# A change to a kernel

A Trainium2 kernel in raw Bass. Each change is traced through the code before it is run; then its result is given, and at the end why.

## The inputs

From the reference program:

~~~python
D_MODEL = 1024
BATCH = 1
SEQ = 256
DEPTH = 1
PLE_DIM = 256
NORM_EPS = 1e-6
NEG_INF = -1e30
N_BRANCH = 4
BRANCH_WIDTH = D_MODEL // 2
ATTN_BLOCK = 128
SWA_HEADS = 8
SWA_KV_HEADS = 2
SWA_HEAD_DIM = 64
SWA_WINDOW = 128
HGRN_HEADS = 4
HGRN_KEY_DIM = 128
HGRN_VAL_DIM = 128
HGRN_CHUNK = 32
HGRN_MIN_F = 1e-6
NSA_HEADS = 8
NSA_KV_HEADS = 2
NSA_HEAD_DIM = 64
NSA_CMP_LEN = 32
NSA_CMP_STRIDE = 16
NSA_CMP_HIDDEN = 256
NSA_SEL_LEN = 64
NSA_TOP_N = 16
NSA_WINDOW = 512
NSA_FORCE_SCORE = 1e6
SSM_HEADS = 8
SSM_HEAD_DIM = 64
SSM_GROUPS = 2
SSM_STATE = 64
SSM_CONV = 4
SSM_CHUNK = 64
SSM_INNER = SSM_HEADS * SSM_HEAD_DIM
SSM_CONV_DIM = SSM_INNER + 2 * SSM_GROUPS * SSM_STATE
MOE_GROUPS = 4
MOE_EXPERTS_PER_GROUP = 8
MOE_EXPERTS = MOE_GROUPS * MOE_EXPERTS_PER_GROUP
MOE_TOP_K = 2
MOE_FF = D_MODEL // 4
IN_WIDTH = sum(w for _, w in IN_SPLITS)
kernel_name = 'hybrid_parallel_swa_hgrn2_nsa_ssd_hmoe'
~~~

The reference program's inputs, by name, type and shape:

~~~text
x: float32 [1, 256, 1024]
p: float32 [1, 1, 256, 256]
w_in: float32 [1, 1024, 9504]
g_mix: float32 [1, 1024]
attn_sinks: float32 [1, 8]
hgrn_lower_bounds: float32 [1, 512]
hgrn_norm_g: float32 [1, 512]
nsa_pos_k: float32 [1, 32, 64]
nsa_pos_v: float32 [1, 32, 64]
nsa_cmp_w1_k: float32 [1, 2048, 256]
nsa_cmp_w2_k: float32 [1, 256, 64]
nsa_cmp_w1_v: float32 [1, 2048, 256]
nsa_cmp_w2_v: float32 [1, 256, 64]
ssm_conv_w: float32 [1, 4, 768]
ssm_conv_b: float32 [1, 768]
ssm_dt_bias: float32 [1, 8]
ssm_A_log: float32 [1, 8]
ssm_D: float32 [1, 8]
ssm_norm_g: float32 [1, 512]
w_branch: float32 [1, 4, 512, 1024]
w_out: float32 [1, 1024, 1024]
g_ffn: float32 [1, 1024]
w_router_grp: float32 [1, 1024, 4]
w_router_exp: float32 [1, 1024, 32]
w_exp_gate: float32 [1, 32, 1024, 256]
w_exp_up: float32 [1, 32, 1024, 256]
w_exp_down: float32 [1, 32, 256, 1024]
g_ple: float32 [1, 1024]
w_ple_gate: float32 [1, 1024, 1024]
w_ple_proj: float32 [1, 256, 1024]
g_final: float32 [1024]
~~~

## The kernel

This version passes the check below. Parts that the changes do not touch are left out, as marked.

~~~python
from contextlib import ExitStack
import concourse.bass as bass
import numpy as np
from concourse import mybir
F32 = mybir.dt.float32
ALU = mybir.AluOpType
ACT = mybir.ActivationFunctionType
X = mybir.AxisListType.X
P = 128
T = 256
QT = T // P
D = 1024
KD = D // P
HEADS, HD = 8, 64
CMP_LEN, CMP_STRIDE = 32, 16
N_CMP = (T - CMP_LEN) // CMP_STRIDE + 1
CMP_PAIRS = CMP_LEN // 2
# ... lines 18 to 23 stand in the diff
NEG = -1e30
GELU_A, GELU_B = 0.7978845608028654, 0.044715
# ... lines 26 to 38 stand in the diff
    i, j = np.arange(P)[:, None], np.arange(P)[None, :]
    c[:, C_ID:C_ID + P] = i == j
# ... lines 41 to 53 left out
    c[:, C_IOTA:C_BIAS] = np.arange(EXPERTS)[None, :]
    for h in range(HEADS):
        at = C_BIAS + h * 3 * P
# ... lines 57 to 62 stand in the diff
        self.sem, self.n = sem, 0
    def on(self, ins):
        ins.then_inc(self.sem, 1)
        self.n += 1
        return self.n
def hybrid_layer(nc, a):
    ctx = ExitStack()
    with ctx:
        def sb(name, n):
            return ctx.enter_context(nc.sbuf_tensor("s_" + name, [P, n], F32))
        def sem(name):
            return ctx.enter_context(nc.semaphore(name))
# ... lines 75 to 79 left out
        p_dram = a["p"][0, 0].rearrange("(q p) d -> p q d", p=P)
        ring = [sb(f"wslot{i}", SLOT) for i in range(SLOTS)]
# ... lines 82 to 88 stand in the diff
        q_swa, q_nsa = sb("q_swa", 1024), sb("q_nsa", 1024)
        kc_raw, vc_raw = sb("kc_raw", 512), sb("vc_raw", 512)
        gate_raw, dt_raw = sb("gate_raw", QT * 24), sb("dt_raw", QT * 8)
        z_seg = sb("z_seg", 1024)
        hq, hf, hi, hg = sb("hq", 1024), sb("hf", 1024), sb("hi", 1024), sb("hg", 1024)
# ... lines 94 to 99 stand in the diff
            v = small[:, so[0]:so[0] + n]
            so[0] += n
# ... lines 102 to 104 left out
        def wk(n, at=None):
# ... lines 106 to 111 left out
        ident = cst[:, C_ID:C_ID + P]
        tri64, blk64 = cst[:, C_TRI64:C_TRI64 + P], cst[:, C_BLK64:C_BLK64 + P]
        tri32 = cst[:, C_TRI32:C_TRI32 + P]
        cm32, cm64 = cst[:, C_CM32:C_CM32 + 4], cst[:, C_CM64:C_CM64 + 2]
        scan_keep = cst[:, C_SCAN:C_SCAN + T]
# ... lines 117 to 129 stand in the diff
        vcP = wk(480).rearrange("p (g l c) -> p g l c", g=2, l=CMP_PAIRS)
        hid = wk(256).rearrange("p (v h g c) -> p v h g c", v=2, h=2, g=2)
# ... lines 132 to 167 left out
        ps = ctx.enter_context(nc.psum_tensor("ps", [P, 8, 512], F32))
        ssq, ms, rms, rstd = sm(2), sm(2), sm(2), sm(2)
# ... lines 170 to 181 left out
        cdec = sm(16)
        sssq, sms, srms, srstd = sm(2), sm(2), sm(2), sm(2)
# ... lines 184 to 194 stand in the diff
        ld_x = [sem("ld_x0"), sem("ld_x1")]
        ld_moe, ld_p = sem("ld_moe"), sem("ld_p")
        ld_w = [sem(f"ld_w{i}") for i in range(SLOTS)]
        dve_step, act_step, pool_step = sem("dve_step"), sem("act_step"), sem("pool_step")
        ssq_done, ms_done, sqrt_done = sem("ssq_done"), sem("ms_done"), sem("sqrt_done")
        xn_done, xT_done, hT_done = sem("xn_done"), sem("xT_done"), sem("hT_done")
        vec_t, vec_ready, zeroed = sem("vec_t"), sem("vec_ready"), sem("zeroed")
        proj_done, seg_ready = sem("proj_done"), sem("seg_ready")
        scores_done, max_done, sink_ready = sem("scores_done"), sem("max_done"), sem("sink_ready")
        exp_done, prob_done = sem("exp_done"), sem("prob_done")
        pT_done, pT_copied, pv_done, y_copied = sem("pT_done"), sem("pT_copied"), sem("pv_done"), sem("y_copied")
        gate_tanh = sem("gate_tanh")
        cmp_in, cmp_hid, cmp_gel, cmp_tanh, cmp_hready = (
            sem("cmp_in"), sem("cmp_hid"), sem("cmp_gel"), sem("cmp_tanh"), sem("cmp_hready"))
        cmp_kv, cmp_kvc, cmp_sc, cmp_sub, cmp_exp, cmp_p, cmp_pT, cmp_pTc = (
            sem("cmp_kv"), sem("cmp_kvc"), sem("cmp_sc"), sem("cmp_sub"), sem("cmp_exp"), sem("cmp_p"),
            sem("cmp_pT"), sem("cmp_pTc"))
        h_arg, h_exp, h_f, h_log, hg_tanh = sem("h_arg"), sem("h_exp"), sem("h_f"), sem("h_log"), sem("hg_tanh")
        h_diff, h_e, h_ops = sem("h_diff"), sem("h_e"), sem("h_ops")
        h_A, h_Am, h_U, h_S, h_O, h_osb, h_iB, h_sq = (
            sem("h_A"), sem("h_Am"), sem("h_U"), sem("h_S"), sem("h_O"), sem("h_osb"), sem("h_iB"), sem("h_sq"))
        h_ms, h_rms, h_y, h_yT, h_yTc = sem("h_ms"), sem("h_rms"), sem("h_y"), sem("h_yT"), sem("h_yTc")
        dt_arg, dt_log, s_conv, s_tanh, s_silu = sem("dt_arg"), sem("dt_log"), sem("s_conv"), sem("s_tanh"), sem("s_silu")
        s_X, s_Xcopy, s_acs, s_dec, s_B, s_Larg, s_Lexp, s_L = (
            sem("s_X"), sem("s_Xcopy"), sem("s_acs"), sem("s_dec"), sem("s_B"), sem("s_Larg"), sem("s_Lexp"), sem("s_L"))
        s_Y, s_state, s_off, s_y, s_sq, s_ms, s_rms, s_n, s_yT, s_yTc = (
            sem("s_Y"), sem("s_state"), sem("s_off"), sem("s_y"), sem("s_sq"), sem("s_ms"), sem("s_rms"), sem("s_n"),
            sem("s_yT"), sem("s_yTc"))
# ... lines 223 to 230 stand in the diff
        def cols(c0, n):
            return [(0, KD * n, w_in[:, :, c0:c0 + n])]
        def pair_cols(c0):
            return [(g * HD, w_in[:, :, c0 + g * 256:c0 + (g + 1) * 256]) for g in range(2)]
        items = []
# ... lines 236 to 261 left out
        count = [0] * SLOTS
# ... lines 263 to 267 left out
        def arrived(eng, name):
            eng.wait_ge(ld_w[slot_of[name]], landed[name])
        GRP = []
        for half in range(2):
# ... lines 272 to 280 left out
        for half in range(2):
# ... lines 282 to 285 left out
        for nm in ("hi", "hg"):
            for q in range(2):
                GRP.append((nm, nm, 512, [("tokq", 0, 512, q)]))
        for k in range(3):
            GRP.append(("xbc", "xd", 776, [("feat", (2 * k + i) * P, P) for i in range(2)]))
# ... lines 291 to 303 stand in the diff
        gpen = rt[:, 104:112].rearrange("p (q n) -> p q n", q=2)
        iom = rt[:, 128:160]
        cand = rt[:, 160:224].rearrange("p (q n) -> p q n", q=2)
        vmask = rt[:, 224:288].rearrange("p (q n) -> p q n", q=2)
        oh1 = rt[:, 288:352].rearrange("p (q n) -> p q n", q=2)
        oh2 = rt[:, 352:416].rearrange("p (q n) -> p q n", q=2)
# ... lines 310 to 320 left out
        def _(sp):
            def load(i):
                name, parts, _, _ = items[i]
                if i >= SLOTS:
                    sp.wait_ge(items[i - SLOTS][2], items[i - SLOTS][3])
                for part in parts:
                    if part[0] in ("pairs", "plain"):
                        kind, width, (at, src) = part
                        wide = ring[i % SLOTS][:, 0:KD * width].rearrange("p (c n) -> p c n", c=KD)
                        if kind == "pairs":
                            for c in range(KD):
                                dst = wide[:, c, 0:512].rearrange("p (j h d) -> p j h d", j=4, h=2)[:, :, at // HD, :]
                                sp.dma_start(dst, src[:, c, :].rearrange("p (j d) -> p j d", j=4)).then_inc(ld_w[i % SLOTS], 16)
                        else:
                            sp.dma_start(wide[:, :, at:at + src.shape[2]], src).then_inc(ld_w[i % SLOTS], 16)
                        continue
                    at, n, src = part[:3]
                    p0 = part[3] if len(part) > 3 else 0
                    np_, c, w = src.shape
                    dst = ring[i % SLOTS][p0:p0 + np_, at:at + n].rearrange("p (c n) -> p c n", c=c)
                    sp.dma_start(dst, src).then_inc(ld_w[i % SLOTS], 16)
            def rows(at, src, n):
                sp.dma_start(vrows[at:at + n, :], src).then_inc(ld_vec, 16)
            for q in range(QT):
                sp.dma_start(xv[:, q, :], x_dram[:, q, :]).then_inc(ld_x[q], 16)
            sp.dma_start(cst[:, 0:C_BIAS], a["cst"][:, 0:C_BIAS]).then_inc(ld_cst, 16)
# ... lines 347 to 354 left out
            rows(V_PV, a["nsa_pos_v"][0].rearrange("(l m) d -> l (m d)", m=2), 16)
            load(0)
# ... lines 357 to 363 stand in the diff
                load(i)
            sp.wait_ge(s_yTc, 2)
# ... lines 366 to 400 stand in the diff
            sp.wait_ge(o_dma, 32)
        @block.tensor
        def _(pe):
            def mm(out, lhsT, rhs, start, stop):
                return pe.matmul(out, lhsT, rhs, start=start, stop=stop, skip_group_check=True)
            def norm_T(m):
                for k in range(4):
                    for i in range(2):
                        c = 2 * k + i
                        for q in range(QT):
                            pe.wait_ge(xn_done, 2 * m + q + 1)
                            src = xnv[:, q, c:D:KD] if m == 1 else xnv[:, q, c * P:(c + 1) * P]
# ... lines 413 to 416 left out
            pe.transpose(ps[:, 6, 0:V_ALL], vrows[0:V_ALL, :], ident[0:V_ALL, 0:V_ALL]).then_inc(vec_t, 1)
            norm_T(0)
            def project(g):
                name, it, width, parts = GRP[g]
                bank = g % 2
                arrived(pe, it)
                if g == 0:
                    pe.wait_ge(hT_done, 4)
# ... lines 425 to 427 left out
                at = 0
# ... lines 429 to 486 left out
            def compress_hidden():
                pe.wait_ge(cmp_in, 2)
                pe.wait_ge(y_copied, 2)
                for v, (it, src) in enumerate((("w1k", kcP), ("w1v", vcP))):
                    arrived(pe, it)
                    w = weights(it, CMP_PAIRS, 256)
                    for hc in range(2):
                        at = 256 + (v * 2 + hc) * 2 * N_CMP
# ... lines 495 to 638 left out
            def merge_gate(i):
                n, k = ORDER[i // 4], i % 4
                it = f"g{n}{k // 2}"
# ... lines 642 to 697 left out
            for q in range(QT):
                for dh in range(2):
                    arrived(pe, f"wo{dh}")
                    if q == 0 and dh == 0:
                        pe.wait_ge(u_done, 16)
                    w = weights(f"wo{dh}", KD, 512)
                    for c in range(KD):
                        last = mm(ps[:, 4 + 2 * q + dh, :], uT[:, c * T + q * P:c * T + (q + 1) * P], w[:, c, :],
# ... lines 706 to 712 stand in the diff
                for c in range(KD):
                    last = mm(ps[:, 4, 64 * q:64 * q + 36], hTv[:, c, q * P:(q + 1) * P], wrv[:, c, :], c == 0, c == KD - 1)
            last.then_inc(rt_done, 1)
            pe.wait_ge(ld_p, 16)
            for k in range(2):
                for q in range(QT):
# ... lines 719 to 770 stand in the diff
                    for c in range(2):
                        last = mm(ps[:, 4 + 2 * q + dh, :], pv_[:, c, q * P:(q + 1) * P], w[:, c, dh * 512:(dh + 1) * 512],
                                  c == 0, c == 1)
            last.then_inc(ple_p, 1)
            norm_T(2)
# ... lines 776 to 782 stand in the diff
                    last.then_inc(ple_g, 1)
        @block.scalar
        def _(act):
            cp, A = act.copy, act.activation
            def square_root(m):
                for q in range(QT):
                    if m == 0:
                        act.wait_ge(ld_x[q], 16)
# ... lines 791 to 797 stand in the diff
                for q in range(QT):
                    act.wait_ge(ms_done, 2 * m + q + 1)
                    act.sqrt(rms[:, q:q + 1], ms[:, q:q + 1]).then_inc(sqrt_done, 1)
            square_root(0)
            def evac(g):
# ... lines 803 to 805 left out
                if name in ("kv_swa", "kv_slc", "kv_win"):
# ... lines 807 to 810 left out
                    cp(t[:, 512:768], b[:, 256:512]).then_inc(seg_ready, 1)
# ... lines 812 to 819 left out
                dst = {0: q_swa[:, 0:512], 1: q_swa[:, 512:1024], 3: gate_raw[:, :], 4: z_seg[:, 0:512],
# ... lines 821 to 836 left out
            def y_tile(s):
                tile, _, closes = tile_of(s)
                if closes:
                    act.wait_ge(pv_done, s + 1)
                    dst = (yT_a if tile < 4 else yT_c)[:, (tile % 4) * T:(tile % 4 + 1) * T]
# ... lines 842 to 900 left out
            def ssd_exp(q):
                act.wait_ge(s_Larg, q + 1)
                for g in range(2):
                    for c in range(2):
                        t = S_CHUNK * (c + 1) - 1
                        src = ps[HD * g:HD * (g + 1), 4 + g, t:512:P]
# ... lines 907 to 909 left out
            for i in range(16):
# ... lines 911 to 927 left out
                if i == 7:
# ... lines 929 to 938 left out
                    A(sdec, sdec, ACT.Exp).then_inc(s_dec, 1)
# ... lines 940 to 957 left out
            A(gexp, gexp, ACT.Exp).then_inc(rt_exp, 1)
            act.wait_ge(rt_d, 1)
# ... lines 960 to 977 stand in the diff
                    act.wait_ge(ple_g, 2 * dh + q + 1)
                    A(gth[q][:, :], ps[:, 2 * q + dh, :], ACT.Tanh, scale=0.5).then_inc(ple_tanh, 1)
                if dh == 0:
# ... lines 981 to 983 left out
        def _(dve):
            step = Count(dve_step)
            def dep(ins):
                step.on(ins)
                dve.wait_ge(dve_step, step.n)
            tt, ts, stt, cp = dve.tensor_tensor, dve.tensor_scalar, dve.scalar_tensor_tensor, dve.tensor_copy
            def norm(m):
                for q in range(QT):
                    dve.wait_ge(ssq_done, 2 * m + q + 1)
                    ts(ms[:, q:q + 1], ssq[:, q:q + 1], 1.0 / D, EPS, ALU.mult, ALU.add).then_inc(ms_done, 1)
# ... lines 994 to 1006 stand in the diff
            dve.wait_ge(vec_t, 1)
            dep(cp(vec[:, :], ps[:, 6, 0:V_ALL]))
            to_hT(0, vec[:, V_GMIX:V_GMIX + 8])
            dve.wait_ge(ld_small, 16 * 4)
            dep(ts(nsinks, sinks, -1.0, None, ALU.mult))
            ts(vgh, vec[:, V_GH:V_GH + 4], 0.5, None, ALU.mult)
            def slot_max(s):
                _, _, _, j, br = SLOT_LIST[s]
                dve.wait_ge(scores_done, s + 1)
                if s == 0:
                    dve.wait_ge(ld_bias, 16)
# ... lines 1018 to 1069 left out
            def compress_max():
                dve.wait_ge(cmp_sc, 1)
                dep(tt(cs, ps[:, 7, 256:496].rearrange("p (h q c) -> p h q c", h=8, q=2), cbias, ALU.add))
                cv = cs.rearrange("p h q c -> p (h q) c")
                dep(dve.tensor_reduce(cmx, cv, X, ALU.max, negate=True))
                tt(cv, cv, cmx[:, :, None].to_broadcast([P, 16, N_CMP]), ALU.add).then_inc(cmp_sub, 1)
            def compress_norm():
                dve.wait_ge(cmp_exp, 1)
                dve.wait_ge(zeroed, 1)
                cv = cs.rearrange("p h q c -> p (h q) c")
# ... lines 1080 to 1136 left out
            def hgrn_ops(h):
# ... lines 1138 to 1146 left out
                half = lambda v: v.rearrange("p (c a) -> p c a", c=H_NC)[:, :, 0:H_CHUNK // 2]
# ... lines 1148 to 1283 left out
            for i in range(16):
# ... lines 1285 to 1296 left out
                if i == 5:
# ... lines 1298 to 1302 left out
                    ts(dtm, dtr, 0.0, None, ALU.max).then_inc(dt_arg, 1)
# ... lines 1304 to 1314 left out
                if i == 10:
                    ssd_y(1)
                    dve.wait_ge(s_sq, 2)
                    ts(sms, sssq, 1.0 / 512, EPS, ALU.mult, ALU.add).then_inc(s_ms, 1)
# ... lines 1319 to 1327 left out
            for n in range(4):
                dve.wait_ge(wo_done, n + 1)
# ... lines 1330 to 1338 stand in the diff
            L4, L32 = lv[:, :, 0:4], lv[:, :, 4:36]
            def b3(v, n):
                return v[:, :, None].to_broadcast([P, 2, n])
            def first_max(out, vals, top, n):
                dep(tt(cand[:, :, 0:n], vals, b3(top, n), ALU.is_equal))
# ... lines 1344 to 1352 left out
            dep(tt(v4, L32.rearrange("p q (g e) -> p q g e", g=GROUPS), goh[:, :, :, None].to_broadcast([P, 2, GROUPS, EPG]), ALU.mult))
            dep(tt(v4, v4, gpen[:, :, :, None].to_broadcast([P, 2, GROUPS, EPG]), ALU.add))
            dep(dve.tensor_reduce(m1, vmask, X, ALU.max))
            first_max(oh1, vmask, m1, EXPERTS)
            dep(stt(vmask, oh1, -3e30, vmask, ALU.mult, ALU.add))
# ... lines 1358 to 1363 stand in the diff
            dve.wait_ge(rt_e, 1)
            dep(ts(w1, e21, 1.0, None, ALU.add))
            dep(dve.reciprocal(w1, w1))
            dep(tt(w1, w1, gw, ALU.mult))
            dep(tt(w2, w1, e21, ALU.mult))
# ... lines 1369 to 1401 stand in the diff
            for dh in range(2):
                for q in range(QT):
                    dve.wait_ge(ple_tanh, 2 * dh + q + 1)
# ... lines 1405 to 1407 left out
                    stt(c, b, 0.5, c, ALU.mult, ALU.add).then_inc(x4_done, 1)
# ... lines 1409 to 1453 left out
~~~

## The check

Each version is built for the chip and then run in the instruction-level simulator with its race detector on. The run must end, and the outputs must be finite and agree with the reference within bounds. A version can fail by a data race, a semaphore race, a deadlock, NaN or inf, wrong values, a read of memory that it has not written, or a refusal by the build. The simulator fills memory that was never written with NaN and refuses most reads of bytes that still belong to an earlier tile.

## Change 1, to the kernel above

~~~diff
--- before.py
+++ after.py
@@ -18,6 +18,9 @@
 H_HEADS, H_CHUNK, H_NC = 4, 32, T // 32
 S_CHUNK = 64
 GROUPS, EXPERTS, FF = 4, 32, 256
+CAP = 32
+QUADS = EXPERTS // 4
+MAX_OVER = 2 * T // (CAP + 1)
 EPG = EXPERTS // GROUPS
 PLE = 256
 EPS = 1e-6
@@ -26,13 +29,15 @@
 SWA_Q, SWA_KV, H_Q, H_F, H_I, H_G, NSA_Q = 0, 512, 768, 1280, 1792, 2304, 2816
 NSA_KV, NSA_GATE, SSM_Z, SSM_X, SSM_DT, MERGE = 3328, 4096, 4120, 4632, 5400, 5408
 SLOTS = 3
+SLOT_E = 3 * KD * FF
 SLOT = KD * 776
 C_ID, C_TRI64, C_BLK64, C_TRI32 = 0, 128, 256, 384
 C_CM32, C_CM64, C_SCAN, C_CBIAS = 512, 516, 518, 774
 C_CVALID = C_CBIAS + HEADS * QT * N_CMP
 C_IOTA = C_CVALID + QT * N_CMP
 C_BIAS = C_IOTA + EXPERTS
-C_ALL = C_BIAS + HEADS * 3 * P
+C_MOE = C_BIAS + HEADS * 3 * P
+C_ALL = C_MOE + 2 * P
 V_GMIX, V_GPLE, V_GH, V_GS, V_CB, V_CW, V_LB, V_PK, V_PV, V_ALL = 0, 8, 16, 20, 24, 30, 54, 58, 74, 90
 def shape_constants():
     c = np.zeros((P, C_ALL), np.float32)
@@ -57,6 +62,8 @@
         c[:, at:at + P] = np.where(j <= i, -slopes[h] * (i - j), NEG)
         c[:, at + P:at + 2 * P] = np.where(j > i, -slopes[h] * (i - j + P), NEG)
         c[:, at + 2 * P:at + 3 * P] = -slopes[h] * (i - j + P)
+    c[:, C_MOE:C_MOE + P] = i < j
+    c[:, C_MOE + P:C_ALL] = 1.0
     return c
 class Count:
     def __init__(self, sem):
@@ -82,7 +89,7 @@
         x = sb("x", QT * D)
         xn = sb("xn", QT * D)
         hT = sb("hT", KD * T)
-        cst = sb("cst", C_ALL)
+        cst = sb("cst", C_MOE)
         vrows = sb("vrows", P)
         vec = sb("vec", V_ALL)
         kv_swa, kv_slc, kv_win = sb("kv_swa", 768), sb("kv_slc", 768), sb("kv_win", 768)
@@ -94,6 +101,7 @@
         xbc = sb("xbc", 1536)
         yT_a, yT_c = sb("yT_a", 1024), sb("yT_c", 1024)
         small = sb("small", 512)
+        over = ctx.enter_context(nc.sbuf_tensor("s_over", [P, 16], mybir.dt.int32))
         work = sb("work", 8064)
         so = [0]
         def sm(n):
@@ -117,13 +125,13 @@
         cbias = cst[:, C_CBIAS:C_CVALID].rearrange("p (h q c) -> p h q c", h=HEADS, q=QT)
         cvalid = cst[:, C_CVALID:C_IOTA].rearrange("p (q c) -> p q c", q=QT)
         iota = cst[:, C_IOTA:C_BIAS]
-        bias = cst[:, C_BIAS:C_ALL].rearrange("p (g j b k) -> p g j b k", g=2, j=4, b=3)
+        bias = cst[:, C_BIAS:C_MOE].rearrange("p (g j b k) -> p g j b k", g=2, j=4, b=3)
         xv = x[:, :].rearrange("p (q d) -> p q d", q=QT)
         xnv = xn[:, :].rearrange("p (q d) -> p q d", q=QT)
         hTv = hT[:, :].rearrange("p (c t) -> p c t", c=KD)
         yT_b, yT_d = q_swa, q_nsa
         uT = cst[:, C_BIAS:C_BIAS + KD * T]
-        spare = cst[:, C_BIAS + KD * T:C_ALL]
+        spare = cst[:, C_BIAS + KD * T:C_MOE]
         sc = wk(768, 0).rearrange("p (u k) -> p u k", u=2)
         pT = wk(768).rearrange("p (u k) -> p u k", u=2)
         kcP = wk(480).rearrange("p (g l c) -> p g l c", g=2, l=CMP_PAIRS)
@@ -184,11 +192,18 @@
         assert so[0] <= 512, so[0]
         comb = z_seg[:, 0:QT * EXPERTS]
         wr = hq[:, 0:KD * 36]
-        actT = [hf[:, 0:512], hf[:, 512:1024]]
-        sil = [hi[:, 0:512], hi[:, 512:1024]]
+        gffn = hi[:, :]
+        ys = hi[:, :]
+        sil = [hf[:, 0:64], hf[:, 64:128]]
+        actT = [hf[:, 128:192], hf[:, 192:256]]
+        strict, ones = kv_slc[:, 0:P], kv_slc[:, P:2 * P]
+        gath = work[:, SLOT_E:SLOT_E + 1024].rearrange("p (c s) -> p c s", c=KD)
+        onehot = work[:, SLOT_E + 1024:SLOT_E + 1280]
+        onehot_w = work[:, SLOT_E + 1280:SLOT_E + 1536]
+        scat = work[:, SLOT_E + 1536:SLOT_E + 1792].rearrange("p (q t) -> p q t", q=QT)
+        f_sil, f_act = q_swa[:, 512:1024], q_nsa[:, 512:1024]
         rt = hg[:, :]
         gf = xbc[:, 0:1024]
-        gffn = z_seg[:, 64:72]
         pT_ple = q_nsa[:, 0:512]
         p_tok = q_swa[:, 0:512]
         ld_cmp, ld_vec, ld_cst, ld_bias, ld_small = sem("ld_cmp"), sem("ld_vec"), sem("ld_cst"), sem("ld_bias"), sem("ld_small")
@@ -223,8 +238,15 @@
         g_done, g_tanh, yp_done, u_done = sem("g_done"), sem("g_tanh"), sem("yp_done"), sem("u_done")
         wo_done, x2_done = sem("wo_done"), sem("x2_done")
         rt_done, rt_sub, rt_exp, rt_d, rt_e = sem("rt_done"), sem("rt_sub"), sem("rt_exp"), sem("rt_d"), sem("rt_e")
-        gu_done, silu_done, act_done, down_done, acc_free = (
-            sem("gu_done"), sem("silu_done"), sem("act_done"), sem("down_done"), sem("acc_free"))
+        gu_done, silu_done, act_done, down_done, sc_done, acc_done = (
+            sem("gu_done"), sem("silu_done"), sem("act_done"), sem("down_done"), sem("sc_done"), sem("acc_done"))
+        m_mask, m_pos, m_S, m_Sw, m_G, m_Gc, m_ST, m_STc, m_y = (
+            sem("m_mask"), sem("m_pos"), sem("m_S"), sem("m_Sw"), sem("m_G"), sem("m_Gc"), sem("m_ST"), sem("m_STc"),
+            sem("m_y"))
+        ld_e = [sem(f"ld_e{i}") for i in range(4)]
+        over_ready, ld_f, f_gu, f_silu, f_act_done, f_down, f_acc = (
+            sem("over_ready"), sem("ld_f"), sem("f_gu"), sem("f_silu"), sem("f_act"), sem("f_down"), sem("f_acc"))
+        x3_done = sem("x3_done")
         ple_T, ple_Tc, ple_p, ple_g, ple_tanh, x4_done = (
             sem("ple_T"), sem("ple_Tc"), sem("ple_p"), sem("ple_g"), sem("ple_tanh"), sem("x4_done"))
         out_done, o_dma = sem("out_done"), sem("o_dma")
@@ -291,13 +313,14 @@
         GRP.append(("dt", "xd", 776, [("tok", 768, 8)]))
         NG = len(GRP)
         assert NG == 24
-        def e_slot(e):
-            return (len(items) + e) % SLOTS
-        def e_landed(e):
-            return count[e_slot(e)] + 48 * (e // SLOTS + 1)
-        ple_slot = [e_slot(EXPERTS + k) for k in range(3)]
-        ple_landed = [e_landed(EXPERTS + k) - 32 for k in range(3)]
+        e_slot = [ring[(len(items) + k) % SLOTS] for k in range(SLOTS)] + [work]
         lg = rt[:, 0:72]
+        mask = rt[:, 416:480].rearrange("p (q n) -> p q n", q=2)
+        nmask = rt[:, 480:544].rearrange("p (q n) -> p q n", q=2)
+        posm = rt[:, 544:616].rearrange("p (q n) -> p q n", q=2)
+        comb_over = rt[:, 616:680].rearrange("p (q n) -> p q n", q=2)
+        cnt, isover, rank, over_f = rt[:, 680:712], rt[:, 712:744], rt[:, 744:776], rt[:, 776:792]
+        pick = q_swa[:, 512:512 + MAX_OVER * EXPERTS].rearrange("p (k e) -> p k e", k=MAX_OVER)
         gexp, gm, m1, m2, mn = rt[:, 72:80], rt[:, 80:82], rt[:, 82:84], rt[:, 84:86], rt[:, 86:88]
         gw, e21, w1, w2 = rt[:, 88:90], rt[:, 90:92], rt[:, 92:94], rt[:, 94:96]
         goh = rt[:, 96:104].rearrange("p (q n) -> p q n", q=2)
@@ -357,7 +380,7 @@
             for dst, src in ((sinks, "attn_sinks"), (alog, "ssm_A_log"), (dtb, "ssm_dt_bias"), (dskip, "ssm_D")):
                 sp.dma_start(dst, a[src][0].partition_broadcast(P)).then_inc(ld_small, 16)
             load(1)
-            sp.dma_start(cst[:, C_BIAS:C_ALL], a["cst"][:, C_BIAS:C_ALL]).then_inc(ld_bias, 16)
+            sp.dma_start(cst[:, C_BIAS:C_MOE], a["cst"][:, C_BIAS:C_MOE]).then_inc(ld_bias, 16)
             sp.dma_start(w2k, a["nsa_cmp_w2_k"][0].rearrange("(c p) d -> p c d", p=P)).then_inc(ld_cmp, 16)
             sp.dma_start(w2v, a["nsa_cmp_w2_v"][0].rearrange("(c p) d -> p c d", p=P)).then_inc(ld_cmp, 16)
             for i in range(2, len(items)):
@@ -366,35 +389,41 @@
             wrv = wr.rearrange("p (c n) -> p c n", c=KD)
             sp.dma_start(wrv[:, :, 0:GROUPS], a["w_router_grp"][0].rearrange("(p c) n -> p c n", c=KD)).then_inc(ld_moe, 16)
             sp.dma_start(wrv[:, :, GROUPS:36], a["w_router_exp"][0].rearrange("(p c) n -> p c n", c=KD)).then_inc(ld_moe, 16)
-            sp.dma_start(gffn, a["g_ffn"][0].rearrange("(p c) -> p c", c=KD)).then_inc(ld_moe, 16)
+            sp.dma_start(gffn, a["g_ffn"][0].partition_broadcast(P)).then_inc(ld_moe, 16)
+            sp.dma_start(kv_slc[:, 0:2 * P], a["cst"][:, C_MOE:C_ALL]).then_inc(ld_moe, 16)
             sp.dma_start(gf, a["g_final"].partition_broadcast(P)).then_inc(ld_moe, 16)
             sp.wait_ge(yp_done, 16)
             sp.dma_start(p_tok.rearrange("p (q n) -> p q n", q=2), p_dram).then_inc(ld_p, 16)
-            def load_expert(e, slot):
-                dst = ring[slot]
-                for at, src in ((0, w_gate), (2048, w_up), (4096, w_down)):
-                    sp.dma_start(dst[:, at:at + 2048], src[e]).then_inc(ld_w[slot], 16)
             w_gate = a["w_exp_gate"][0].rearrange("e (p c) n -> e p (c n)", c=KD)
             w_up = a["w_exp_up"][0].rearrange("e (p c) n -> e p (c n)", c=KD)
             w_down = a["w_exp_down"][0].rearrange("e (p c) n -> e p (c n)", c=2)
-            for e in range(SLOTS):
-                before = items[len(items) - SLOTS + e]
+            def load_expert(e, slot, arrived):
+                for at, src in ((0, w_gate), (2048, w_up), (4096, w_down)):
+                    sp.dma_start(slot[:, at:at + 2048], src[e]).then_inc(arrived, 16)
+            load_expert(3, e_slot[3], ld_e[3])
+            for k in range(SLOTS):
+                before = items[len(items) - SLOTS + k]
                 sp.wait_ge(before[2], before[3])
-                load_expert(e, e_slot(e))
-            with sp.Fori(0, 9) as it:
-                for k in range(SLOTS):
-                    sp.wait_ge(down_done, it * SLOTS + (k + 1))
-                    load_expert(bass.ds(it * SLOTS + (k + SLOTS), 1), e_slot(k))
-            for e in (30, 31):
-                sp.wait_ge(down_done, e - 2)
-                load_expert(e, e_slot(e))
+                load_expert(k, e_slot[k], ld_e[k])
+            with sp.Fori(1, QUADS) as it:
+                for k in range(4):
+                    sp.wait_ge(down_done, it * 4 + (k - 3))
+                    load_expert(bass.ds(it * 4 + k, 1), e_slot[k], ld_e[k])
             wp = a["w_ple_proj"][0].rearrange("(c p) n -> p c n", p=P)
             wg = a["w_ple_gate"][0].rearrange("(c p) n -> p c n", p=P)
             for k, src in enumerate((wp, wg[:, :, 0:512], wg[:, :, 512:1024])):
-                sp.wait_ge(down_done, 30 + k)
+                sp.wait_ge(down_done, EXPERTS - 3 + k)
                 n = src.shape[1] * src.shape[2]
-                sp.dma_start(ring[ple_slot[k]][:, 0:n].rearrange("p (c n) -> p c n", c=src.shape[1]), src)\
-                  .then_inc(ld_w[ple_slot[k]], 16)
+                sp.dma_start(e_slot[k][:, 0:n].rearrange("p (c n) -> p c n", c=src.shape[1]), src).then_inc(ld_e[k], 16)
+            sp.wait_ge(down_done, EXPERTS)
+            sp.wait_ge(over_ready, 1)
+            n_over = sp.value_load(over[0:1, 15:16], min_val=0, max_val=MAX_OVER)
+            with sp.If(n_over > 0):
+                with sp.Fori(0, MAX_OVER) as it:
+                    with sp.If(n_over > it):
+                        sp.wait_ge(f_acc, it + 1)
+                        e = sp.value_load(over[0:1, bass.ds(it, 1)], min_val=0, max_val=EXPERTS - 1)
+                        load_expert(bass.ds(e, 1), e_slot[3], ld_f)
             for q in range(QT):
                 sp.wait_ge(out_done, q + 1)
                 sp.dma_start(out_dram[:, q, :], xnv[:, q, :]).then_inc(o_dma, 16)
@@ -706,7 +735,7 @@
                                   c == 0, c == KD - 1)
                     last.then_inc(wo_done, 1)
             norm_T(1)
-            pe.wait_ge(ld_moe, 16 * 4)
+            pe.wait_ge(ld_moe, 16 * 5)
             pe.wait_ge(hT_done, 8)
             wrv = wr.rearrange("p (c n) -> p c n", c=KD)
             for q in range(QT):
@@ -719,52 +748,118 @@
                     last = pe.transpose(ps[:, 5, (2 * k + q) * P:(2 * k + q + 1) * P],
                                         p_tok[:, q * PLE + k * P:q * PLE + (k + 1) * P], ident)
             last.then_inc(ple_T, 1)
-            def gate_up(e, slot, sets, ready):
-                ready(e)
-                w = ring[slot]
+            pe.wait_ge(m_mask, 1)
+            mm(ps[:, 4, 0:32], strict, mask[:, 0, :], True, True)
+            mm(ps[:, 4, 32:64], strict, mask[:, 1, :], True, False)
+            mm(ps[:, 4, 32:64], ones, mask[:, 0, :], False, True)
+            mm(ps[:, 4, 64:96], ones, mask[:, 0, :], True, False)
+            mm(ps[:, 4, 64:96], ones, mask[:, 1, :], False, True).then_inc(m_pos, 1)
+            def gather(k, first=False):
+                pe.wait_ge(m_S, k + 1)
+                if not first:
+                    pe.wait_ge(m_Gc, k)
+                for c in range(KD):
+                    for q in range(QT):
+                        last = mm(ps[:, 4 + c // 4, (c % 4) * P:(c % 4 + 1) * P], xnv[:, q, c:D:KD],
+                                  onehot[:, q * P:(q + 1) * P], q == 0, q == 1)
+                last.then_inc(m_G, 1)
+            def scatter_matrix(k, first=False):
+                pe.wait_ge(m_Sw, k + 1)
+                if not first:
+                    pe.wait_ge(acc_done, k * 2)
+                for q in range(QT):
+                    last = pe.transpose(ps[:, 6, q * P:(q + 1) * P], onehot_w[:, q * P:(q + 1) * P], ident)
+                last.then_inc(m_ST, 1)
+            def gate_up(it, i, first=False):
+                pe.wait_ge(ld_e[i], it * 48 + 48)
+                if i == 0:
+                    pe.wait_ge(m_Gc, it + 1)
+                if not (first and i < 2):
+                    pe.wait_ge(act_done, it * 4 + (i - 1))
+                w = e_slot[i]
                 for b in range(2):
                     wv = w[:, b * 2048:(b + 1) * 2048].rearrange("p (c n) -> p c n", c=KD)
                     for j in range(2):
+                        at = b * 64 + j * 32
                         for c in range(KD):
-                            last = mm(ps[:, 2 * sets + b, j * T:(j + 1) * T], wv[:, c, j:FF:2], hTv[:, c, :],
+                            last = mm(ps[:, i % 2, at:at + CAP], wv[:, c, j:FF:2], gath[:, c, CAP * i:CAP * (i + 1)],
                                       c == 0, c == KD - 1)
                 last.then_inc(gu_done, 1)
-            def down(e, slot, sets):
-                pe.wait_ge(act_done, e + 1)
-                pe.wait_ge(acc_free, e + 1)
-                wv = ring[slot][:, 4096:6144].rearrange("p (j n) -> p j n", j=2)
-                av = actT[sets].rearrange("p (j t) -> p j t", j=2)
-                for q in range(QT):
-                    for dh in range(2):
-                        for j in range(2):
-                            last = mm(ps[:, 4 + 2 * q + dh, :], av[:, j, q * P:(q + 1) * P],
-                                      wv[:, j, dh * 512:(dh + 1) * 512], j == 0, j == 1)
+            def down(it, i):
+                pe.wait_ge(act_done, it * 4 + (i + 1))
+                wv = e_slot[i][:, 4096:6144].rearrange("p (j n) -> p j n", j=2)
+                for dh in range(2):
+                    for j in range(2):
+                        last = mm(ps[CAP * i:CAP * (i + 1), 2 + dh, :], actT[i % 2][:, j * CAP:(j + 1) * CAP],
+                                  wv[:, j, dh * 512:(dh + 1) * 512], j == 0, j == 1)
                 last.then_inc(down_done, 1)
-            def first(e):
-                pe.wait_ge(ld_w[e_slot(e)], e_landed(e))
-            gate_up(0, e_slot(0), 0, first)
-            with pe.Fori(0, 5) as it:
-                for k in range(6):
-                    def ready(e, k=k):
-                        n = k + 1
-                        pe.wait_ge(ld_w[e_slot(n)], it * 96 + e_landed(n))
-                        if n >= 2:
-                            pe.wait_ge(act_done, it * 6 + (n - 1))
-                        else:
-                            pe.wait_ge(acc_free, it * 6 + 1)
-                    gate_up(None, e_slot(k + 1), (k + 1) % 2, ready)
-                    down(it * 6 + k, e_slot(k), k % 2)
-            def last_ready(e):
-                pe.wait_ge(ld_w[e_slot(e)], e_landed(e))
-                pe.wait_ge(act_done, e - 1)
-            gate_up(31, e_slot(31), 1, last_ready)
-            down(30, e_slot(30), 0)
-            down(31, e_slot(31), 1)
-            arrived_ple = lambda k: pe.wait_ge(ld_w[ple_slot[k]], ple_landed[k])
+            def scatter(k, q):
+                if q == 0:
+                    pe.wait_ge(m_y, k + 1)
+                    pe.wait_ge(m_STc, k + 1)
+                else:
+                    pe.wait_ge(acc_done, k * 2 + 1)
+                for dh in range(2):
+                    last = mm(ps[:, 6 + dh, :], scat[:, q, :], ys[:, dh * 512:(dh + 1) * 512], True, True)
+                last.then_inc(sc_done, 1)
+            gather(0, first=True)
+            gate_up(0, 0, first=True)
+            gate_up(0, 1, first=True)
+            down(0, 0)
+            gate_up(0, 2)
+            down(0, 1)
+            gate_up(0, 3)
+            gather(1)
+            scatter_matrix(0, first=True)
+            down(0, 2)
+            def group(it, last_group=False):
+                gate_up(it, 0)
+                down(it - 1, 3)
+                gate_up(it, 1)
+                scatter(it - 1, 0)
+                down(it, 0)
+                gate_up(it, 2)
+                scatter(it - 1, 1)
+                down(it, 1)
+                gate_up(it, 3)
+                if not last_group:
+                    gather(it + 1)
+                scatter_matrix(it)
+                down(it, 2)
+            with pe.Fori(1, QUADS - 1) as it:
+                group(it)
+            group(QUADS - 1, last_group=True)
+            down(QUADS - 1, 3)
+            scatter(QUADS - 1, 0)
+            scatter(QUADS - 1, 1)
+            pe.wait_ge(over_ready, 1)
+            n_over = pe.value_load(over[0:1, 15:16], min_val=0, max_val=MAX_OVER)
+            with pe.If(n_over > 0):
+                with pe.Fori(0, MAX_OVER) as it:
+                    with pe.If(n_over > it):
+                        pe.wait_ge(ld_f, it * 48 + 48)
+                        for b in range(2):
+                            wv = e_slot[3][:, b * 2048:(b + 1) * 2048].rearrange("p (c n) -> p c n", c=KD)
+                            for j in range(2):
+                                for c in range(KD):
+                                    last = mm(ps[:, b, j * T:(j + 1) * T], wv[:, c, j:FF:2], hTv[:, c, :],
+                                              c == 0, c == KD - 1)
+                        last.then_inc(f_gu, 1)
+                        pe.wait_ge(f_act_done, it + 1)
+                        wv = e_slot[3][:, 4096:6144].rearrange("p (j n) -> p j n", j=2)
+                        av = f_act.rearrange("p (j t) -> p j t", j=2)
+                        for q in range(QT):
+                            for dh in range(2):
+                                for j in range(2):
+                                    last = mm(ps[:, 4 + 2 * q + dh, :], av[:, j, q * P:(q + 1) * P],
+                                              wv[:, j, dh * 512:(dh + 1) * 512], j == 0, j == 1)
+                        last.then_inc(f_down, 1)
+            def arrived_ple(k):
+                pe.wait_ge(ld_e[k], 48 * QUADS + 16)
             arrived_ple(0)
             pe.wait_ge(ple_Tc, 1)
-            pe.wait_ge(acc_free, 33)
-            w = ring[ple_slot[0]][:, 0:2048].rearrange("p (c n) -> p c n", c=2)
+            pe.wait_ge(x3_done, 1)
+            w = e_slot[0][:, 0:2048].rearrange("p (c n) -> p c n", c=2)
             pv_ = pT_ple.rearrange("p (c t) -> p c t", c=2)
             for q in range(QT):
                 for dh in range(2):
@@ -776,7 +871,7 @@
             pe.wait_ge(hT_done, 12)
             for dh in range(2):
                 arrived_ple(1 + dh)
-                w = ring[ple_slot[1 + dh]][:, 0:4096].rearrange("p (c n) -> p c n", c=KD)
+                w = e_slot[1 + dh][:, 0:4096].rearrange("p (c n) -> p c n", c=KD)
                 for q in range(QT):
                     for c in range(KD):
                         last = mm(ps[:, 2 * q + dh, :], hTv[:, c, q * P:(q + 1) * P], w[:, c, :], c == 0, c == KD - 1)
@@ -791,7 +886,7 @@
                     elif m == 1:
                         act.wait_ge(x2_done, 2 * (q + 1))
                     elif m == 2:
-                        act.wait_ge(acc_free, 33)
+                        act.wait_ge(x3_done, 1)
                     else:
                         act.wait_ge(x4_done, 4)
                     A(xnv[:, q, :], xv[:, q, :], ACT.Square, accum_out=ssq[:, q:q + 1]).then_inc(ssq_done, 1)
@@ -960,18 +1055,41 @@
             A(e21, e21, ACT.Exp).then_inc(rt_e, 1)
             act.wait_ge(ple_T, 1)
             cp(pT_ple, ps[:, 5, :]).then_inc(ple_Tc, 1)
-            def silu(e, b, waits):
-                waits()
-                A(sil[b], ps[:, 2 * b, :], ACT.Silu).then_inc(silu_done, 1)
-            def silu_ready(e, used):
-                act.wait_ge(gu_done, e)
-                if used is not None:
-                    act.wait_ge(act_done, used)
-            silu(0, 0, lambda: silu_ready(1, None))
-            silu(1, 1, lambda: silu_ready(2, None))
-            with act.Fori(1, 16) as it:
-                for k in range(2):
-                    silu(None, k, lambda k=k: silu_ready(it * 2 + (k + 1), it * 2 + (k - 1)))
+            def tokens(k):
+                act.wait_ge(m_G, k + 1)
+                for half in range(2):
+                    last = cp(gath[:, 4 * half:4 * half + 4, :], ps[:, 4 + half, :].rearrange("p (c s) -> p c s", c=4))
+                last.then_inc(m_Gc, 1)
+            def outputs(k):
+                act.wait_ge(down_done, k * 4 + 4)
+                for dh in range(2):
+                    last = cp(ys[:, dh * 512:(dh + 1) * 512], ps[:, 2 + dh, :])
+                last.then_inc(m_y, 1)
+            def silu(it, i):
+                act.wait_ge(gu_done, it * 4 + (i + 1))
+                A(sil[i % 2], ps[:, i % 2, 0:64], ACT.Silu).then_inc(silu_done, 1)
+            tokens(0)
+            for i in range(4):
+                silu(0, i)
+            tokens(1)
+            def group(it, last_group=False):
+                silu(it, 0)
+                outputs(it - 1)
+                for i in range(1, 4):
+                    silu(it, i)
+                if not last_group:
+                    tokens(it + 1)
+            with act.Fori(1, QUADS - 1) as it:
+                group(it)
+            group(QUADS - 1, last_group=True)
+            outputs(QUADS - 1)
+            act.wait_ge(over_ready, 1)
+            n_over = act.value_load(over[0:1, 15:16], min_val=0, max_val=MAX_OVER)
+            with act.If(n_over > 0):
+                with act.Fori(0, MAX_OVER) as it:
+                    with act.If(n_over > it):
+                        act.wait_ge(f_gu, it + 1)
+                        A(f_sil, ps[:, 0, :], ACT.Silu).then_inc(f_silu, 1)
             square_root(2)
             for dh in range(2):
                 for q in range(QT):
@@ -994,13 +1112,18 @@
                 for q in range(QT):
                     dve.wait_ge(sqrt_done, 2 * m + q + 1)
                     dep(dve.reciprocal(rstd[:, q:q + 1], rms[:, q:q + 1]))
-                    if m < 3:
+                    if m == 1:
+                        stt(xnv[:, q, :], xv[:, q, :], rstd[:, q:q + 1], gffn, ALU.mult, ALU.mult).then_inc(xn_done, 1)
+                    elif m < 3:
                         ts(xnv[:, q, :], xv[:, q, :], rstd[:, q:q + 1], None, ALU.mult).then_inc(xn_done, 1)
                     else:
                         stt(xnv[:, q, :], xv[:, q, :], rstd[:, q:q + 1], gf, ALU.mult, ALU.mult).then_inc(out_done, 1)
             def to_hT(m, gain):
                 for k in range(4):
                     dve.wait_ge(xT_done, 4 * m + k + 1)
+                    if gain is None:
+                        cp(hTv[:, 2 * k:2 * k + 2, :], ps[:, k, :].rearrange("p (c t) -> p c t", c=2)).then_inc(hT_done, 1)
+                        continue
                     tt(hTv[:, 2 * k:2 * k + 2, :], ps[:, k, :].rearrange("p (c t) -> p c t", c=2),
                        gain[:, 2 * k:2 * k + 2, None].to_broadcast([P, 2, T]), ALU.mult).then_inc(hT_done, 1)
             norm(0)
@@ -1330,9 +1453,9 @@
                 c = x[:, n * 512:(n + 1) * 512]
                 stt(c, ps[:, 4 + n, :], 0.5, c, ALU.mult, ALU.add).then_inc(x2_done, 1)
             dve.wait_ge(x2_done, 4)
+            dve.wait_ge(ld_moe, 16 * 5)
             norm(1)
-            dve.wait_ge(ld_moe, 16 * 4)
-            to_hT(1, gffn)
+            to_hT(1, None)
             dve.wait_ge(rt_done, 1)
             lv = lg.rearrange("p (q n) -> p q n", q=2)
             dep(cp(lv, ps[:, 4, 0:128].rearrange("p (q n) -> p q n", q=2)[:, :, 0:36]))
@@ -1358,6 +1481,9 @@
             dep(dve.tensor_reduce(m2, vmask, X, ALU.max))
             tt(e21, m2, m1, ALU.subtract).then_inc(rt_d, 1)
             first_max(oh2, vmask, m2, EXPERTS)
+            tt(mask, oh1, oh2, ALU.add).then_inc(m_mask, 1)
+            dve.wait_ge(m_mask, 1)
+            dep(ts(nmask, mask, -1000.0, 1000.0, ALU.mult, ALU.add))
             dve.wait_ge(rt_exp, 1)
             dep(dve.tensor_reduce(gw, gexp.rearrange("p (q n) -> p q n", q=2), X, ALU.add))
             dep(dve.reciprocal(gw, gw))
@@ -1369,33 +1495,83 @@
             dep(tt(oh1, oh1, b3(w1, EXPERTS), ALU.mult))
             dep(tt(oh2, oh2, b3(w2, EXPERTS), ALU.mult))
             cv = comb.rearrange("p (q e) -> p q e", q=2)
-            tt(cv, oh1, oh2, ALU.add).then_inc(acc_free, 1)
-            def expert_act(b, wait):
-                wait()
-                tt(actT[b], sil[b], ps[:, 2 * b + 1, :], ALU.mult).then_inc(act_done, 1)
-            def accumulate(e, w, wait):
-                wait()
-                for q in range(QT):
-                    for dh in range(2):
-                        c = xv[:, q, dh * 512:(dh + 1) * 512]
-                        last = stt(c, ps[:, 4 + 2 * q + dh, :], w(q), c, ALU.mult, ALU.add)
-                last.then_inc(acc_free, 1)
-            def at(sem_, v):
-                return lambda: dve.wait_ge(sem_, v)
-            def acc_wait(v):
-                def f():
-                    dve.wait_ge(down_done, v)
-                    dve.wait_ge(acc_free, v)
-                return f
-            expert_act(0, at(silu_done, 1))
-            with dve.Fori(0, 15) as it:
-                for k in range(2):
-                    expert_act((k + 1) % 2, at(silu_done, it * 2 + (k + 2)))
-                    accumulate(None, lambda q, k=k: cv[:, q, bass.ds(it * 2 + k, 1)], acc_wait(it * 2 + (k + 1)))
-            expert_act(1, at(silu_done, 32))
-            for e in (30, 31):
-                accumulate(e, lambda q, e=e: cv[:, q, e:e + 1], acc_wait(e + 1))
-            dve.wait_ge(acc_free, 33)
+            dep(tt(cv, oh1, oh2, ALU.add))
+            dve.wait_ge(m_pos, 1)
+            dve.memset(posm[:, :, EXPERTS:36], 1000.0)
+            dep(tt(posm[:, :, 0:EXPERTS], ps[:, 4, 0:64].rearrange("p (q e) -> p q e", q=2), nmask, ALU.add))
+            dep(cp(cnt, ps[:, 4, 64:96]))
+            def one_hot(k):
+                out = onehot.rearrange("p (q i s) -> p q i s", q=2, i=4)
+                tt(out, iota[:, None, None, :].to_broadcast([P, 2, 4, CAP]),
+                   posm[:, :, bass.ds(k * 4, 4), None].to_broadcast([P, 2, 4, CAP]), ALU.is_equal).then_inc(m_S, 1)
+            def one_hot_weights(k):
+                dve.wait_ge(m_S, k + 1)
+                tt(onehot_w.rearrange("p (q i s) -> p q i s", q=2, i=4), onehot.rearrange("p (q i s) -> p q i s", q=2, i=4),
+                   cv[:, :, bass.ds(k * 4, 4), None].to_broadcast([P, 2, 4, CAP]), ALU.mult).then_inc(m_Sw, 1)
+            def copy_scatter_matrix(k):
+                dve.wait_ge(m_ST, k + 1)
+                cp(scat, ps[:, 6, 0:256].rearrange("p (q t) -> p q t", q=2)).then_inc(m_STc, 1)
+            def expert_act(it, i):
+                dve.wait_ge(silu_done, it * 4 + (i + 1))
+                tt(actT[i % 2], sil[i % 2], ps[:, i % 2, 64:128], ALU.mult).then_inc(act_done, 1)
+            def accumulate(k, q):
+                dve.wait_ge(sc_done, k * 2 + (q + 1))
+                c = xv[:, q, :].rearrange("p (a n) -> p a n", a=2)
+                tt(c, c, ps[:, 6:8, :], ALU.add).then_inc(acc_done, 1)
+            one_hot(0)
+            one_hot_weights(0)
+            dve.wait_ge(m_G, 1)
+            one_hot(1)
+            dep(stt(comb_over, posm[:, :, 0:EXPERTS], float(CAP), cv, ALU.is_ge, ALU.mult))
+            dep(ts(isover, cnt, float(CAP), None, ALU.is_gt))
+            dep(dve.tensor_tensor_scan(rank, ones[:, 0:EXPERTS], isover, 0.0, ALU.mult, ALU.add))
+            dep(tt(pick, rank[:, None, :].to_broadcast([P, MAX_OVER, EXPERTS]),
+                   iota[:, 1:MAX_OVER + 1, None].to_broadcast([P, MAX_OVER, EXPERTS]), ALU.is_equal))
+            dep(tt(pick, pick, isover[:, None, :].to_broadcast([P, MAX_OVER, EXPERTS]), ALU.mult))
+            dep(tt(pick, pick, iota[:, None, :].to_broadcast([P, MAX_OVER, EXPERTS]), ALU.mult))
+            dve.tensor_reduce(over_f[:, 0:MAX_OVER], pick, X, ALU.add)
+            dep(cp(over_f[:, 15:16], rank[:, EXPERTS - 1:EXPERTS]))
+            cp(over[:, :], over_f).then_inc(over_ready, 1)
+            for i in range(4):
+                expert_act(0, i)
+            copy_scatter_matrix(0)
+            one_hot_weights(1)
+            dve.wait_ge(m_G, 2)
+            one_hot(2)
+            def group(it, last_group=False):
+                expert_act(it, 0)
+                expert_act(it, 1)
+                accumulate(it - 1, 0)
+                expert_act(it, 2)
+                accumulate(it - 1, 1)
+                expert_act(it, 3)
+                copy_scatter_matrix(it)
+                if not last_group:
+                    one_hot_weights(it + 1)
+                    dve.wait_ge(m_G, it + 2)
+                    one_hot(it + 2)
+            with dve.Fori(1, QUADS - 1) as it:
+                group(it)
+            group(QUADS - 1, last_group=True)
+            accumulate(QUADS - 1, 0)
+            accumulate(QUADS - 1, 1)
+            dve.wait_ge(over_ready, 1)
+            dve.memset(over_f[:, 0:1], 0.0).then_inc(f_acc, 1)
+            n_over = dve.value_load(over[0:1, 15:16], min_val=0, max_val=MAX_OVER)
+            with dve.If(n_over > 0):
+                with dve.Fori(0, MAX_OVER) as it:
+                    with dve.If(n_over > it):
+                        e = dve.value_load(over[0:1, bass.ds(it, 1)], min_val=0, max_val=EXPERTS - 1)
+                        dve.wait_ge(f_silu, it + 1)
+                        tt(f_act, f_sil, ps[:, 1, :], ALU.mult).then_inc(f_act_done, 1)
+                        dve.wait_ge(f_down, it + 1)
+                        dve.wait_ge(f_acc, it + 1)
+                        for q in range(QT):
+                            for dh in range(2):
+                                c = xv[:, q, dh * 512:(dh + 1) * 512]
+                                last = stt(c, ps[:, 4 + 2 * q + dh, :], comb_over[:, q, bass.ds(e, 1)], c, ALU.mult, ALU.add)
+                        last.then_inc(f_acc, 1)
+            dve.memset(over_f[:, 0:1], 0.0).then_inc(x3_done, 1)
             norm(2)
             to_hT(2, vec[:, V_GPLE:V_GPLE + 8])
             dve.wait_ge(ple_p, 1)
~~~

### Trace

1. The hunks, in order.
- Constants: `CAP` = 32, `QUADS` = 8, `MAX_OVER` = 512//33 = 15. `SLOT_E` = 6144. `C_MOE` splits off 256 constant columns, now loaded into `kv_slc`.
- Buffers: `cst` stays the same size as before, `over` is int32 [P,16], `gffn`/`ys` share `hi`, and `sil`/`actT` sit in `hf`. `gath`, `onehot`, `onehot_w` and `scat` are in `work` at 6144..7936.
- Semaphores: `m_*`, `ld_e`, `f_*`, `sc_done`, `acc_done` and `x3_done` are new.
- Router views in `rt`: `mask`, `nmask`, `posm`, `comb_over` and others, up to column 792. `pick` is in `q_swa`.
- SP: a broadcast `gffn`, the extra constant load (`ld_moe` 80), four expert slots, and overflow loads.
- PE: count matmuls into bank 4, gathers into 4/5, gate/up into 0/1, down into 2/3, scatter into 6/7, and an overflow path.
- ACT: `tokens`, `outputs`, `silu`, overflow silu.
- DVE: `gffn` in norm(1), `to_hT(1, None)`, one-hot building, `expert_act`, `accumulate`, overflow accumulation.

2. Spaces and bounds. `work` is used to 6144+1792 = 7936 of 8064. `pick` ends at 512+480 = 992. `over_f` columns 0..14 hold ids and column 15 the total. `one_hot(it + 2)` at it=6 reads `posm` columns 32..35. Does anyone write them? `dve.memset(posm[:, :, EXPERTS:36], 1000.0)` does, and 1000 matches no slot number. This closes.

3. Routing values. `strict` is i<j, so as lhsT it gives for token j the number of earlier chosen tokens. The second half adds `ones` times the first half's mask. A chosen token gets `nmask` = 0, others 1000. Positions 0..31 go to the compact path and `comb_over` takes positions >= 32, so no token is counted twice. `rank` is the running sum of `isover`, and comparing it with iota 1..15 picks each overflowing expert once. In bank 4 the group at 32:64 starts and then accumulates with no other start between, so its bits stay set.

4. Gate/up on banks 0/1. `gate_up(it, i)` waits for `act_done` = 4it+i-1, which means expert i-2 has been consumed: gate_up(1,0) waits 3, gate_up(7,3) waits 30. `silu` writes `sil[i % 2]` only after that gate_up. For `actT[i % 2]`, down(i-2) stands ahead of gate_up(i) on PE, and the Trainium skill's TensorE page says matmuls complete in program order. This closes.

5. Down, outputs and scatter. down(it,0) overwrites bank rows 0..31 after scatter(it-1,0), which waited `m_y` = it. So ACT has read banks 2/3. `outputs(k)` rewrites `ys` after `down_done` = 4k+4, reached behind scatter(k-1,1). scatter(k,1) waits `acc_done` 2k+1, and scatter_matrix(k) waits 2k. For k=7 these are 15 and 14. `scat` is rewritten after accumulate(k-1,1) waited `sc_done` 2k.

6. Could the four streams block each other? Trip it=1: PE gate_up(1,0) needs `ld_e[0]` 96, whose load needs `down_done` 1, and `m_Gc` 2 from tokens(1). scatter(0,0) needs `m_y` 1 (down 4 is already issued) and `m_STc` 1. DVE accumulate(0,0) follows expert_act(1,1), which needs only gate_up(1,1). gather(2) needs `m_S` 3, and `one_hot(2)` came before the loop. At it=6, `one_hot(8)` waits `m_G` 8 from gather(7). The chain ends.

7. Gathers in the steady state. gather(k) waits `m_S` k+1 and `m_Gc` k, so ACT has emptied banks 4 and 5. `gath` is rewritten only after gather(it+1), behind gate_up(it,3). `onehot` is rewritten after `m_G`. All closed for k >= 1.

8. The first gather drops one wait: `if not first: pe.wait_ge(m_Gc, k)`. What last used banks 4 and 5? Bank 4 was read by DVE into `posm` and `cnt`, each under `dep`, before `one_hot(0)`, so `m_S` covers it. Bank 5 received the PLE transposes, and ACT reads them: `act.wait_ge(ple_T, 1)`, then `cp(pT_ple, ps[:, 5, :]).then_inc(ple_Tc, 1)`.

9. Does anything make gather(0) follow that copy? PE after `ple_T` waits `m_mask` 1, issues the bank 4 matmuls, then waits `m_S` 1 and writes `ps[:, 4 + c // 4, ...]`, bank 5 for c = 4..7. Both semaphores come from DVE. DVE's last wait on ACT before `one_hot(0)` is `rt_e` 1, raised by `A(e21, e21, ACT.Exp)`, which stands in front of the bank 5 copy. Its later wait is `m_pos`, from PE. The printed DVE lines from `rt_e` to `one_hot(0)` wait on neither `ple_Tc` nor any later ACT increment. The only wait on `ple_Tc` is in the PLE part, after all experts.

10. Did the removed code order it? The removed `down` wrote banks 4..7 after `act_done`, which came from `silu_done`, issued by ACT behind the copy. gather(0) now writes before any silu, so that link is gone. The copy reads all 128 partitions and 512 columns of bank 5, the same bytes gather(0) writes. The PSUM page of the Trainium skill requires a semaphore guard by bank and quadrant, since a TensorE write beside a ScalarE read collides. DVE's dozen small operations after `rt_e` make the copy likely to finish first in time, but that is no ordering.

11. Overflow path. PE, SP, ACT and DVE all wait `over_ready` before loading the count. The load into slot 3 waits `down_done` 32 and `f_acc` it+1. The bank 4..7 writes wait `f_act_done`, behind the last accumulates. `x3_done` then gates Square and PLE. This closes.

12. `load_expert(3, e_slot[3], ld_e[3])` fills `work` 0..6143 after only `yp_done` 16. Whether the merge stage keeps temporaries there is in left-out lines, as are the last readers of `kv_slc`. These stay open and carry no weight.

13. Weighing. Values, bounds and waits in the steady loop hold. The bank 5 pair of step 9 lacks an ordering on every schedule, and it comes before any expert output exists. A detector working from semaphore order should report PE's write in gather(0) against ACT's `pT_ple` read. Only one that judges by elapsed time would let it through. The forecast is a data race.

Verdict before the run: it fails with a data race (chance of passing: 27 in 100).

### Result

The version failed with a data race.

~~~text
PsumBankConflict: PSUM bank conflict (core 0): PE WRITE(ps) and the earlier Activation READ(ps) both use PSUM bank 5, partitions 0-31, and nothing orders them: the earlier instruction is Activation instruction #193 and engine PE is only synchronized with Activation instructions through #192.
Prior Instruction I-2862 : ACT TensorCopy wait:S[ple_T]>=1 out=[dt.float32@s_q_nsa_set:[[1024, 128], [1, 512]]] in=[dt.float32@ps_set+2560:[[4096, 128], [1, 512]]]  update:S[ple_Tc]++1
Current Instruction I-1809 :  PE Matmult out=[dt.float32@ps_set+2560:[[4096, 128], [1, 128]]] in=[dt.float32@s_work_set+7168:[[8064, 128], [1, 128]], dt.float32@s_xn_set+4:[[2048, 128], [8, 128]]] start_tensor_calc=True stop_tensor_calc=False tile_size=(128, 128) tile_position=(0, 0) 
~~~

## Trying a fix

Step 9 found this: Activation #193 is the `pT_ple` copy, and PE knows Activation only through #192. Offset 2560 is bank 5; `s_xn`+4 marks c = 4 of `gather(0)`. Its skipped wait needs a `ple_Tc` counterpart there, so the steady gathers stay unchanged.

~~~diff
--- before.py
+++ after.py
@@ -759,4 +759,6 @@
                 if not first:
                     pe.wait_ge(m_Gc, k)
+                else:
+                    pe.wait_ge(ple_Tc, 1)
                 for c in range(KD):
                     for q in range(QT):
~~~

`ple_Tc` rises when the bank 5 copy completes, so `gather(0)` can no longer write beside it. The copy needs only `ple_T`, issued earlier on PE, and ACT's earlier router steps, so no cycle arises. The count stays 1, and the later PLE wait still holds. Everything after the first gather is untested: the dynamic loops, the quadrant outputs and the overflow branch may hide another fault, though their printed waits close. Chance of passing: 77 in 100.

The patched version failed with a data race.

~~~text
RaceCondition: Single-core race (core 0)
WRITE(s_work) without proper synchronization with prior op READ(s_work) which is DVE instruction #437, but this WRITE is only synchronized with DVE instructions through #436.
Prior Instruction I-3783 : DVE TensorTensor wait:S[m_S]>=1 out=[dt.float32@s_work_set+7424:[[8064, 128], [1, 256]]] in=[dt.float32@s_work_set+7168:[[8064, 128], [1, 256]], dt.float32@s_z_seg_set:[[1024, 128], [32, 2], [1, 4], [0, 32]]] op=AluOpType.mult  update:S[m_Sw]++1
Current Instruction I-3785 : DVE TensorTensor wait:S[m_G]>=1 out=[dt.float32@s_work_set+7168:[[8064, 128], [1, 256]]] in=[dt.float32@s_cst_set+1044:[[4148, 128], [0, 2], [0, 4], [1, 32]], dt.float32@s_hg_set+548:[[1024, 128], [36, 2], [1, 4], [0, 32]]] op=AluOpType.is_equal  update:S[m_S]++1
  Fil
~~~

### A second try, on top of the first

The bank 5 report is gone; a fault it hid now shows. DVE #437, I-3783, is `one_hot_weights(0)`: it reads `onehot` at 7168 and raises `m_Sw`. I-3785 is `one_hot(1)`, overwriting those bytes behind `m_G` 1. PE's `gather(0)` waited only for `m_S` 1, so `m_G` orders DVE through #436, `one_hot(0)`. The change's `one_hot(1)` call set it off; every later `one_hot(it + 2)` repeats it. A wait for the read's own `m_Sw` increment is missing; inside `one_hot_weights` it covers all calls. The same slip stands at the closing `x3_done` memset: with no overflow, it rewrites the first `f_acc` memset's column with no wait between. That needs `f_acc` 1. The message's last line is cut after `Fil`.

~~~diff
--- before.py
+++ after.py
@@ -1511,4 +1511,5 @@
                 tt(onehot_w.rearrange("p (q i s) -> p q i s", q=2, i=4), onehot.rearrange("p (q i s) -> p q i s", q=2, i=4),
                    cv[:, :, bass.ds(k * 4, 4), None].to_broadcast([P, 2, 4, CAP]), ALU.mult).then_inc(m_Sw, 1)
+                dve.wait_ge(m_Sw, k + 1)
             def copy_scatter_matrix(k):
                 dve.wait_ge(m_ST, k + 1)
@@ -1560,4 +1561,5 @@
             dve.wait_ge(over_ready, 1)
             dve.memset(over_f[:, 0:1], 0.0).then_inc(f_acc, 1)
+            dve.wait_ge(f_acc, 1)
             n_over = dve.value_load(over[0:1, 15:16], min_val=0, max_val=MAX_OVER)
             with dve.If(n_over > 0):
~~~

Each new wait names an increment DVE has just issued, so neither can deadlock, and `m_Sw` k+1 matches one increment per call. Same-engine rewrites of `actT`, `scat`, `gath`, `ys` and `x` are ordered through PE by `act_done`, `m_STc`, `m_Gc`, `m_y` and `acc_done`. Still unproven are the expert values, the register loops and the overflow branch; the printed waits there close, which favours a pass. Chance of passing: 77 in 100.

The patched version passed the check.

The pass bears out `ple_Tc` before `gather(0)` and the `m_Sw` wait; both faults are cured by real orderings, and the patched version was not run on a chip. The first try's "their printed waits close" was false: `one_hot(it + 2)` in the loop lacked one, as `one_hot(1)` did. The second try's "waited only for `m_S` 1" leaves out `ple_Tc`, an ACT increment that does not cover DVE #437. The `f_acc` wait is unproven, since no run tested it alone. No printed line shows whether the check's inputs overflow an expert, so the overflow branch stays unproven too.

## Why change 1 failed

The deciding rule is the PSUM page's in the Trainium skill: engines that share a bank and quadrant need a semaphore between them. An increment covers nothing its engine issues later. Before the change, `down` was ordered behind the copy through `act_done` and `silu_done`.

The check holds the second fault to a like rule: DVE's rewrite of bytes it has read needs a wait or an explicit drain that covers that read, and `m_G` 1 answers for DVE's `m_S` 1 increment, not for its `m_Sw` 1.

The PSUM page says a TensorE write beside a ScalarE read of one bank and quadrant collides, with wrong data and status 1004. A late copy could also read gathered tokens. A chip is therefore exposed whenever timing lets them meet (not run).

The trace in hindsight. The forecast was right. Step 9 decided it, with step 10 naming the lost `down` order.

Step 6, "needs only gate_up(1,1)", leaves out a link: `expert_act(1, 1)` waits `silu_done` 6, and that silu stands behind `outputs(0)`, which waits `down_done` 4. The chain still ends, because `down(0, 3)` precedes `gate_up(1, 1)` on PE.

Step 7, "All closed for k >= 1", is false, and so is step 13 where it says that the waits in the steady loop hold. The second run reported `one_hot(1)`, and `one_hot(it + 2)` in the loop had the same gap.

Step 11, "This closes", passed over a pair: with `n_over` = 0, the memsets that raise `f_acc` and `x3_done` write the same bytes of `over_f` with no DVE wait between them. The patched version waits there. No run shows a report on that pair, and both write 0.0.

Step 12 rested on left-out lines. The patched version keeps both loads, so the simulator accepts them; for a chip they stay open.

To carry over. When a rewritten stage makes PE write a PSUM bank earlier, find the bank's last read or write on each other engine and check that a wait covers that instruction's own increment or that of a later compute instruction or drain of its engine, not the increment of the instruction before it. Ask the same of a buffer that one engine both reads and rewrites.
